# A change to a kernel

A Trainium2 kernel in raw Bass. Each change is traced through the code before it is run; then its result is given, and at the end why.

## The inputs

From the reference program:

~~~python
D_MODEL = 1024
BATCH = 1
SEQ = 512
DEPTH = 2
N_BRANCH = 4
BRANCH_WIDTH = D_MODEL // 2
POOL_WINDOWS = (2, 4, 8, 16)
POOL_GROUPS = len(POOL_WINDOWS)
POOL_GROUP_DIM = BRANCH_WIDTH // POOL_GROUPS
HGRN_HEAD_DIM = 128
HGRN_HEADS = BRANCH_WIDTH // HGRN_HEAD_DIM
HGRN_CHUNK = 64
GMLP_CHUNK = 128
GMLP_GROUPS = 4
GMLP_GROUP_DIM = BRANCH_WIDTH // GMLP_GROUPS
FOX_HEAD_DIM = 128
FOX_HEADS = BRANCH_WIDTH // FOX_HEAD_DIM
FOX_BLOCK = 128
N_IN = BRANCH_WIDTH * (1 + 4 + 2 + 3) + FOX_HEADS
PEER_HEADS = 8
PEER_N_KEYS = 128
PEER_N_EXPERTS = PEER_N_KEYS * PEER_N_KEYS
PEER_TOPK = 16
PEER_QUERY_DIM = 256
PEER_HALF = PEER_QUERY_DIM // 2
PEER_BLOCK = 128
ALPHA = (2.0 * DEPTH) ** 0.25
BETA = (8.0 * DEPTH) ** -0.25
LN_EPS = 1e-5
RMS_EPS = 1e-6
NEG_BIG = -1e30
kernel_name = "hybrid_pool_hgrn2_gmlp_fox_peer_deepnorm"
_drawn_inputs = setup_inputs
def setup_inputs(seed: int = 0) -> dict:
    key = jax.random.key(seed)
    ks = jax.random.split(key, 24)
    f32 = jnp.float32
    L, D, W = DEPTH, D_MODEL, BRANCH_WIDTH
    def nrm(k, shape, scale):
        return jax.random.normal(k, shape, f32) * scale
    return {
        "x": nrm(ks[0], (BATCH, SEQ, D), 1.0),
        "w_in": nrm(ks[1], (L, D, N_IN), D ** -0.5),
        "b_fox_f": nrm(ks[2], (L, FOX_HEADS), 0.1),
        "pool_w": nrm(ks[3], (L, POOL_GROUPS, POOL_GROUP_DIM, POOL_GROUP_DIM), POOL_GROUP_DIM ** -0.5),
        "pool_scale": 1.0 + nrm(ks[4], (L, W), 0.02),
        "hgrn_lb_logits": nrm(ks[5], (L, W), 0.1),
        "hgrn_norm_g": 1.0 + nrm(ks[6], (L, HGRN_HEAD_DIM), 0.02),
        "gmlp_ln_g": 1.0 + nrm(ks[7], (L, W), 0.02),
        "gmlp_ln_b": nrm(ks[8], (L, W), 0.02),
        "gmlp_ws": nrm(ks[9], (L, GMLP_GROUPS, GMLP_CHUNK, GMLP_CHUNK), 0.02),
        "gmlp_bs": 1.0 + nrm(ks[10], (L, GMLP_GROUPS, GMLP_CHUNK), 0.01),
        "w_gate": nrm(ks[11], (L, D, N_BRANCH * D), D ** -0.5),
        "b_gate": nrm(ks[12], (L, N_BRANCH * D), 0.02),
        "w_branch": nrm(ks[13], (L, N_BRANCH, W, D), BETA * W ** -0.5),
        "w_out": nrm(ks[14], (L, D, D), BETA * D ** -0.5),
        "ln1_g": 1.0 + nrm(ks[15], (L, D), 0.02),
        "ln1_b": nrm(ks[16], (L, D), 0.02),
        "peer_wq": nrm(ks[17], (L, D, PEER_HEADS * PEER_QUERY_DIM), D ** -0.5),
        "peer_keys": nrm(ks[18], (L, 2, PEER_HEADS, PEER_N_KEYS, PEER_HALF), PEER_HALF ** -0.5),
        "peer_u": nrm(ks[19], (L, PEER_N_EXPERTS, D), D ** -0.5),
        "peer_v": nrm(ks[20], (L, PEER_N_EXPERTS, D), BETA),
        "ln2_g": 1.0 + nrm(ks[21], (L, D), 0.02),
        "ln2_b": nrm(ks[22], (L, D), 0.02),
    }
def setup_inputs(seed=0):
    import zlib
    import numpy as np
    out = dict(_drawn_inputs(seed))
    spreads = {}
    factors = {'b_fox_f': 3.092,
     'pool_scale': 3.573,
     'hgrn_lb_logits': 8.0,
     'hgrn_norm_g': 4.133,
     'gmlp_ln_g': 29.332,
     'gmlp_ln_b': 29.96,
     'gmlp_bs': 14.59,
     'b_gate': 4.354}
    for name, (base, spread) in spreads.items():
        noise = np.random.default_rng([zlib.crc32(name.encode()), seed]).standard_normal(out[name].shape)
        drawn = base * np.exp(spread * noise) if base else spread * noise
        out[name] = __import__('jax').numpy.asarray(drawn.astype(out[name].dtype))
    for name, factor in factors.items():
        out[name] = (out[name] * factor).astype(out[name].dtype)
    return out
~~~

## The kernel

This version passes the check below. Parts that the changes do not touch are left out, as marked.

~~~python
import math
from contextlib import ExitStack
import concourse.bass as bass
from concourse import mybir
F32 = mybir.dt.float32
F32R = mybir.dt.float32r
U32 = mybir.dt.uint32
ALU = mybir.AluOpType
ACT = mybir.ActivationFunctionType
AX = mybir.AxisListType.X
ds = bass.ds
P = 128
D_MODEL = 1024
SEQ = 512
DEPTH = 2
KT = D_MODEL // P
NT = SEQ // P
# ... lines 18 to 26 left out
RMS_EPS = 1e-6
NEG_BIG = -1e30
LOWEST = -3.0e38
FOX_SCALE = float(P) ** -0.5
LEVELS = (64, 32, 16, 8)
# ... lines 32 to 37 stand in the diff
N_HI, N_HG, N_GV, N_FV = range(4)
W_IN_ORDER = (0, 1, 5, 7, 2, 8, 3, 4, 6, 9)
def make_link(eng, sem, start=0):
    done = [0]
    def link(ins):
        done[0] += 1
        ins.then_inc(sem, 1)
        eng.wait_ge(sem, start + done[0])
    link.done = done
    return link
def as_f32(v):
    return v.bitcast(F32)
def matmul_split(nc, out, lhsT, rhs, first, last):
    (lh, ll), (rh, rl) = lhsT, rhs
    nc.tensor.matmul(out, lh, rl, start=first, stop=False)
    nc.tensor.matmul(out, lh, rh, start=False, stop=False)
    return nc.tensor.matmul(out, ll, rh, start=False, stop=last)
def build_program(nc, a):
    with ExitStack() as whole:
        sems = {}
        def sem(name):
            if name not in sems:
                sems[name] = whole.enter_context(nc.semaphore(name))
            return sems[name]
        def sb(ctx, name, shape, dt=F32):
            return ctx.enter_context(nc.sbuf_tensor(name, shape, dt))
        bank = [whole.enter_context(nc.psum_tensor(f"bank{i}", [P, 512], F32)) for i in range(8)]
        xh = sb(whole, "xT_high", [P, KT, SEQ], F32R)
        xl = sb(whole, "xT_low", [P, KT, SEQ], F32R)
        ident = sb(whole, "ident", [P, P])
        iota_row = sb(whole, "iota_row", [P, P])
# ... lines 69 to 78 left out
        def clear(prefix=""):
            with nc.Block() as block:
                @block.gpsimd
                def _(pool):
                    for name, s in sems.items():
                        if name.startswith(prefix):
                            pool.sem_clear(s)
        def norm_stage(tag, x_tok, load_g, load_b, out_proj=None):
            x_dram = a["out"].rearrange("o (t p) d -> p (o t) d", p=P)
            with ExitStack() as ctx:
# ... lines 89 to 102 left out
                turned = sem(f"ln_turned")
# ... lines 104 to 107 left out
                w_high = sem(f"ln_w_high")
                w_low = sem(f"ln_w_low")
                if out_proj:
                    w_dram, merged = out_proj
                    w_raw = sb(ctx, "wo_raw", [P, 4, D_MODEL])
                    wh = sb(ctx, "wo_high", [P, KT, D_MODEL], F32R)
                    wl = sb(ctx, "wo_low", [P, KT, D_MODEL], F32R)
# ... lines 115 to 163 left out
                        def low(t):
                            for half in range(2):
                                dve.wait_ge(high_done, 2 * t + half + 1)
                                s = (slice(None), slice(4 * half, 4 * half + 4), slice(t * P, (t + 1) * P))
                                nc.vector.tensor_tensor(xl[s], bank[2 * (t % 2) + half][:].rearrange("p (q n) -> p q n", q=4),
                                                        as_f32(xh[s]), ALU.subtract).then_inc(low_done, 1)
# ... lines 170 to 202 left out
                        def high(t):
                            for half in range(2):
                                act.wait_ge(turned, 2 * t + half + 1)
                                nc.scalar.activation(xh[:, 4 * half:4 * half + 4, t * P:(t + 1) * P],
                                                     bank[2 * (t % 2) + half][:].rearrange("p (q n) -> p q n", q=4),
                                                     ACT.Copy).then_inc(high_done, 1)
# ... lines 209 to 310 left out
                        def high(i, b):
                            act.wait_ge(mm_done, 8 * i + 4 * b + 4)
                            for r in range(2):
                                act.wait_ge(loaded[r], 32 * i + 16 * b + 16)
                                nc.scalar.activation(wh[:, b, 4 * r:4 * r + 4, :], raw[:, r], ACT.Copy).then_inc(w_high, 1)
# ... lines 316 to 322 left out
                        def low(i, b):
                            for r in range(2):
                                dve.wait_ge(w_high, 4 * i + 2 * b + r + 1)
                                nc.vector.tensor_tensor(wl[:, b, 4 * r:4 * r + 4, :], raw[:, r], as_f32(wh[:, b, 4 * r:4 * r + 4, :]),
                                                        ALU.subtract).then_inc(w_low, 1)
# ... lines 328 to 333 left out
        with ExitStack() as ctx:
# ... lines 335 to 346 left out
            with nc.Block() as block:
                @block.sync
                def _(sp):
                    sp.dma_start(x_tok[:], a["x"].rearrange("o (t p) d -> p (o t) d", p=P)).then_inc(x_in, 16)
                    sp.dma_start(lbl[:], a["hgrn_lb_logits"]).then_inc(lb_in, 16)
                    sp.wait_ge(x_in, 16)
                    sp.dma_start(a["out"].rearrange("o (t p) d -> p (o t) d", p=P), x_tok[:]).then_inc(x_out0, 16)
                    sp.wait_ge(x_out0, 16)
# ... lines 355 to 390 left out
                def _(pe):
# ... lines 392 to 401 left out
                def _(dve):
# ... lines 403 to 434 left out
                def _(act):
                    act.wait_ge(lb_shift, 1)
                    nc.scalar.activation(lb_exp[:], lbl[:], ACT.Exp).then_inc(lb_expd, 1)
                    for n in range(2 * NT):
                        t, half = n // 2, n % 2
                        act.wait_ge(turned0, n + 1)
                        nc.scalar.activation(xh[:, 4 * half:4 * half + 4, t * P:(t + 1) * P],
                                             bank[n][:].rearrange("p (q n) -> p q n", q=4), ACT.Copy).then_inc(copied0, 1)
        with nc.Fori(0, DEPTH) as layer:
            with ExitStack() as upper:
                with ExitStack() as mix:
                    projT = sb(mix, "projT", [P, 6, 4, SEQ])
                    with ExitStack() as ctx:
                        projN = sb(ctx, "projN", [P, 4, NT, W])
                        ffT = sb(ctx, "ffT", [WT, SEQ])
                        with ExitStack() as c2:
                            w_ff = sb(c2, "w_ff", [P, KT, WT])
                            project_stage("in", lambda n: a["w_in"][layer, n], 3, projT, 2, projN, (w_ff, a["w_ff"][layer], ffT))
                        mixer_stage(nc, a, layer, sb, sem, bank, projT, projN, ffT, ident, lvl_mask, neg_mask, head_sel,
                                    pool_rc, scan_keep, one_minus_lb)
                    x_tok = upper.enter_context(nc.sbuf_tensor("x_tok", [P, NT, D_MODEL], F32, side="right"))
                    merging = ExitStack()
                    merged = merging.enter_context(nc.sbuf_tensor("merged", [P, KT, SEQ], F32, side="right"))
                    merge_stage(nc, a, layer, sb, sem, bank, projT, xh, xl, merged)
                norm_stage("ln1", x_tok, a["ln1_g"][layer].partition_broadcast(P), a["ln1_b"][layer].partition_broadcast(P),
                           out_proj=(a["w_out"][layer], merged))
                merging.close()
                with ExitStack() as ffn:
                    rowT = sb(ffn, "rowT", [P, SEQ])
                    colT = sb(ffn, "colT", [P, SEQ])
                    gateT = sb(ffn, "gateT", [P, SEQ])
                    with ExitStack() as ctx:
# ... lines 467 to 473 stand in the diff
                norm_stage("ln2", x_tok, a["ln2_g"][layer].partition_broadcast(P), a["ln2_b"][layer].partition_broadcast(P))
            clear()
def merge_stage(nc, a, layer, sb, sem, bank, projT, xh, xl, merged):
    KW = KT + WT
    with ExitStack() as ctx:
        brh = sb(ctx, "brh", [P, 2, WT, SEQ], F32R)
        brl = sb(ctx, "brl", [P, 2, WT, SEQ], F32R)
        raw = sb(ctx, "mg_raw", [P, 2, KW, P])
        wh = sb(ctx, "mg_wh", [P, 2, KW, P], F32R)
        wl = sb(ctx, "mg_wl", [P, 2, KW, P], F32R)
        b_gate = sb(ctx, "b_gate", [P, KT, 4])
        gate = sb(ctx, "gate", [P, 2, SEQ])
        prod = sb(ctx, "prod", [P, 2, SEQ])
# ... lines 487 to 489 left out
        w_high = sem("mg_w_high")
        w_low = sem("mg_w_low")
# ... lines 492 to 500 left out
        with nc.Block() as block:
            @block.sync
            def _(sp):
                sp.dma_start(b_gate[:], a["b_gate"][layer]).then_inc(bias_in, 16)
                for m in range(4):
                    def load(n, dt, b):
                        sp.wait_ge(w_low, n + 1)
                        sp.dma_start(raw[:, b], a["w_merge"][layer, m, dt]).then_inc(loaded[b], 16)
                    units(sp, m, load)
            @block.tensor
            def _(pe):
                pe.sem_inc(br_mm, 2)
                for m in range(4):
                    pe.wait_ge(br_low, m + 1)
                    def multiply(n, dt, b):
                        pe.wait_ge(gated, n + 1)
                        pe.wait_ge(w_low, n + 3)
                        for k in range(KT):
                            mm = matmul_split(nc, bank[b][:], (wh[:, b, k, :], wl[:, b, k, :]), (xh[:, k, :], xl[:, k, :]),
                                              k == 0, k == KT - 1)
                        mm.then_inc(gate_mm, 1)
                        pe.wait_ge(prods, n + 1)
                        for k in range(WT):
                            mm = matmul_split(nc, bank[2 + b][:], (wh[:, b, KT + k, :], wl[:, b, KT + k, :]),
                                              (brh[:, m % 2, k, :], brl[:, m % 2, k, :]), k == 0, k == WT - 1)
                        mm.then_inc(br_mm, 1)
                    units(pe, m, multiply)
            @block.scalar
            def _(act):
                act.sem_inc(gated, 2)
                def split_branch(m):
                    if m >= 2:
                        act.wait_ge(br_mm, KT * (m - 1) + 2)
                    nc.scalar.activation(brh[:, m % 2], projT[:, m], ACT.Copy).then_inc(br_high, 1)
                def high(n, b):
                    act.wait_ge(br_mm, n + 1)
                    act.wait_ge(loaded[b], 16 * (n // 2) + 16 if isinstance(n, int) else 8 * (n - b) + 16)
                    nc.scalar.activation(wh[:, b], raw[:, b], ACT.Copy).then_inc(w_high, 1)
# ... lines 539 to 542 left out
                for m in range(4):
                    if m < 3:
                        split_branch(m + 1)
                    def sigmoids(n, dt, b, last=False):
                        act.wait_ge(gate_mm, n + 1)
                        act.wait_ge(prods, n + 1)
                        nc.scalar.activation(gate[:, b, :], bank[b][:], ACT.Sigmoid, bias=b_gate[:, ds(dt, 1), m]).then_inc(gated, 1)
# ... lines 550 to 560 left out
            def _(dve):
                V = nc.vector
                dve.sem_inc(w_low, 2)
                dve.sem_inc(prods, 2)
                dve.sem_inc(added, 2)
                def split_branch(m):
                    dve.wait_ge(br_high, m + 1)
                    V.tensor_tensor(brl[:, m % 2], projT[:, m], as_f32(brh[:, m % 2]), ALU.subtract).then_inc(br_low, 1)
                def low(n, b):
                    dve.wait_ge(w_high, n + 1)
                    V.tensor_tensor(wl[:, b], raw[:, b], as_f32(wh[:, b]), ALU.subtract).then_inc(w_low, 1)
# ... lines 572 to 574 left out
                for m in range(4):
                    if m < 3:
                        split_branch(m + 1)
                    def products(n, dt, b, last=False):
# ... lines 579 to 581 left out
                        if m == 0:
                            V.tensor_tensor(merged[:, ds(dt, 1), :], gate[:, b:b + 1, :], bank[2 + b][:].unsqueeze(1), ALU.mult).then_inc(prods, 1)
                            V.engine_nop().then_inc(added, 1)
                        else:
                            V.tensor_tensor(prod[:, b, :], gate[:, b, :], bank[2 + b][:], ALU.mult).then_inc(prods, 1)
                            dve.wait_ge(prods, n + 3)
                            V.tensor_tensor(merged[:, ds(dt, 1), :], merged[:, ds(dt, 1), :], prod[:, b:b + 1, :], ALU.add).then_inc(added, 1)
                        if not last:
                            low(n + 2, b)
                    if m < 3:
                        units(dve, m, products)
                    else:
                        with dve.Fori(0, KT // 2 - 1) as i:
                            for b in range(2):
# ... lines 596 to 602 stand in the diff
        sc = sb(ctx, "sc", [P, N_LISTS, P])
        sc2 = sb(ctx, "sc2", [P, N_LISTS, P])
        best = sb(ctx, "best", [P, N_LISTS, K])
        best_ix = sb(ctx, "best_ix", [P, N_LISTS, K], U32)
        best_ixf = sb(ctx, "best_ixf", [P, N_LISTS, K])
        cand = sb(ctx, "cand", [P, H, K * K])
        cand2 = sb(ctx, "cand2", [P, H, K * K])
        top = sb(ctx, "top", [P, H, K])
        pos = sb(ctx, "pos", [P, H, K], U32)
# ... lines 612 to 618 stand in the diff
        total = sb(ctx, "total", [P, H])
        keys_in = sem("rt_keys_in")
        scored = sem("rt_scored")
        sc_ready = sem("rt_sc_ready")
        sc_free = sem("rt_sc_free")
        shifted = sem("rt_shifted")
        expd = sem("rt_expd")
        routed = sem("rt_routed")
# ... lines 627 to 688 stand in the diff
                    link(ins)
                    for n in range(N_LISTS):
                        V.max_index(best_ix[:, n, 0:8], best[:, n, 0:8], sc[:, n, :])
                        ins = V.match_replace(sc2[:, n, :], best[:, n, 0:8], sc[:, n, :], LOWEST)
                    link(ins)
                    V.engine_nop().then_inc(sc_free, 1)
# ... lines 695 to 702 left out
                    link(V.tensor_tensor(cand[:].rearrange("p h (i j) -> p h i j", i=K),
                                         pairs[:, :, 0, :].unsqueeze(3).to_broadcast([P, H, K, K]),
                                         pairs[:, :, 1, :].unsqueeze(2).to_broadcast([P, H, K, K]), ALU.add))
                    for h in range(H):
                        ins = V.max(top[:, h, 0:8], cand[:, h, :])
                    link(ins)
                    for h in range(H):
                        V.max_index(pos[:, h, 0:8], top[:, h, 0:8], cand[:, h, :])
                        ins = V.match_replace(cand2[:, h, :], top[:, h, 0:8], cand[:, h, :], LOWEST)
                    link(ins)
                    for h in range(H):
                        ins = V.max(top[:, h, 8:16], cand2[:, h, :])
                    link(ins)
# ... lines 716 to 721 stand in the diff
                    link(V.tensor_scalar(rank[:, 1, :], pf, K - 1, None, ALU.bitwise_and))
                    link(V.tensor_copy(rankf[:], rank[:]))
                    lists = best_ixf[:].rearrange("p (h two) k -> p h two k", two=2)
# ... lines 725 to 734 stand in the diff
                    link(V.tensor_tensor(gate[:], gate[:], total[:].unsqueeze(2).to_broadcast([P, H, K]), ALU.mult))
                    V.engine_nop().then_inc(routed, 1)
def spread_stage(nc, a, sb, sem, bank, iota_row, rowT, colT, gateT):
    STEP = 16
    with ExitStack() as ctx:
        hot_row = sb(ctx, "hot_row", [P, STEP, P])
        hot_col = sb(ctx, "hot_col", [P, STEP, P])
        cols = sb(ctx, "cols", [P, 3, STEP])
        rows = sb(ctx, "rows", [P, STEP // 2])
        stage = sb(ctx, "stage", [P, 2, P, TB])
# ... lines 745 to 750 left out
        with nc.Block() as block:
# ... lines 752 to 757 left out
            def _(pool):
                def body(n, b, q, m):
                    pool.wait_ge(spread, 4 * n + 4)
                    nc.gpsimd.tensor_copy(rows[:], rowT[:, ds(n * STEP + STEP // 2, STEP // 2)])
                    pool.drain()
                    for s in range(STEP // 2):
                        ins = nc.gpsimd.tensor_scalar(hot_row[:, STEP // 2 + s, :], iota_row[:], rows[:, s:s + 1], None, ALU.is_equal)
                        if s % 4 == 3:
                            ins.then_inc(rows_hot, 1)
                steps(pool, body)
            @block.vector
            def _(dve):
                def body(n, b, q, m):
# ... lines 771 to 773 left out
                    nc.vector.tensor_copy(cols[:, 1, :], gateT[:, ds(n * STEP, STEP)]).then_inc(chain, 1)
# ... lines 775 to 784 left out
                dve.sem_inc(cols_hot, 4)
                steps(dve, body)
            @block.tensor
            def _(pe):
                pe.sem_inc(spread, 4)
                def body(n, b, q, m):
                    for g in range(4):
# ... lines 792 to 795 left out
                        for s in range(4):
                            mm = nc.tensor.matmul(bank[g][:, s * P:(s + 1) * P], hot_row[:, 4 * g + s, :], hot_col[:, 4 * g + s, :],
                                                  start=True, stop=True)
                        mm.then_inc(spread, 1)
                steps(pe, body)
            @block.scalar
            def _(act):
                act.sem_inc(kept, 4)
                act.sem_inc(stored[0], 16)
                act.sem_inc(stored[1], 16)
                def body(n, b, q, m):
                    act.wait_ge(stored[b], 16 * m + 16)
                    for g in range(4):
                        act.wait_ge(spread, 4 * n + g + 5)
                        nc.scalar.activation(stage[:, b, :, ds(q * STEP + 4 * g, 4)],
                                             bank[g][:].rearrange("p (t c) -> p c t", t=4), ACT.Copy).then_inc(kept, 1)
                steps(act, body)
            @block.sync
            def _(sp):
                per = 4 * TB // STEP
                with sp.Fori(0, NTB // 2) as m:
                    for b in range(2):
                        sp.wait_ge(kept, (2 * m + b) * per + per + 4)
                        sp.dma_start(a["gates"][:, 2 * m + b], stage[:, b]).then_inc(stored[b], 16)
                for b in range(2):
                    sp.wait_ge(stored[b], 16 * (NTB // 2) + 16)
def experts_stage(nc, a, layer, sb, sem, bank, xh, xl, x_tok):
    V, A = nc.vector, nc.scalar.activation
    H = EC // 2
    with ExitStack() as ctx:
        ur = sb(ctx, "u_raw", [P, EC, KT, P])
        uh = sb(ctx, "u_high", [P, EC, KT, P], F32R)
        ul = sb(ctx, "u_low", [P, EC, KT, P], F32R)
        vr = sb(ctx, "v_raw", [P, EC, D_MODEL])
        vh = sb(ctx, "v_high", [P, EC, D_MODEL], F32R)
        vl = sb(ctx, "v_low", [P, EC, D_MODEL], F32R)
        G = sb(ctx, "G", [P, NTB, EC, TB])
        hid = sb(ctx, "hid", [P, EC, SEQ])
# ... lines 834 to 840 stand in the diff
        v_low = sem("ex_v_low")
        h_mm = sem("ex_h_mm")
        h_act = sem("ex_h_act")
        w_mul = sem("ex_w_mul")
        w_high = sem("ex_w_high")
        w_low = sem("ex_w_low")
# ... lines 847 to 869 stand in the diff
                pe.sem_inc(y_mm, 16)
                def hidden(n):
                    for c in range(EC):
                        pe.wait_ge(h_act, EC * n + c + 1)
                        pe.wait_ge(u_low, EC * n + c + 5)
                        for k in range(KT):
                            mm = matmul_split(nc, bank[c][:], (uh[:, c, k, :], ul[:, c, k, :]), (xh[:, k, :], xl[:, k, :]),
# ... lines 877 to 900 stand in the diff
                def split_u(n, c):
# ... lines 902 to 925 stand in the diff
                dve.sem_inc(v_low, 4)
                dve.sem_inc(w_mul, 4)
                dve.sem_inc(w_low, 4)
                dve.sem_inc(y_add, 8)
                V.tensor_scalar(x_tok[:], x_tok[:], ALPHA, None, ALU.mult).then_inc(scaled, 1)
                dve.wait_ge(scaled, 1)
# ... lines 932 to 973 stand in the diff
    NL = len(LEVELS)
    with ExitStack() as ctx:
        tmp = [sb(ctx, f"tmp{i}", [P, WT, SEQ]) for i in range(2)]
        att = sb(ctx, "att", [P, NT, WT, P])
# ... lines 978 to 1020 left out
        after = ([(("level", i), 2) for i in range(NL + 1)] + [(("keys", 0), 1)] + [(("tile", t), 1) for t in range(NT)]
                 + [(("norm", 0), 2)])
        first_step, at = {}, 0
        for part, count in after:
# ... lines 1025 to 1030 left out
        with nc.Block() as block:
            @block.sync
            def _(sp):
                for name, dst, src in (
# ... lines 1035 to 1039 left out
                    sp.dma_start(dst[:], src).then_inc(params_in[name], 16)
                sp.dma_start(bs_row[:].rearrange("p g t -> p (g t)"),
                             a["gmlp_bs"][layer].partition_broadcast(P)).then_inc(params_in["bs"], 16)
            @block.gpsimd
            def _(pool):
                nc.gpsimd.memset(fones[:], 1.0).then_inc(fones_done, 1)
                pool.wait_ge(params_in["ws"], 16)
                nc.gpsimd.affine_select(out=ws[:], in_=ws[:], compare_op=ALU.is_ge, fill=0.0, base=0,
                                        pattern=[[0, WT], [1, P]], channel_multiplier=-1).then_inc(ws_masked, 1)
# ... lines 1049 to 1060 left out
                def turn(n):
                    pe.wait_ge(fx_p, n + 1)
                    if n:
                        pe.wait_ge(fx_pt, n)
                    for j in range(n % NT + 1):
                        mm = nc.tensor.transpose(bank[6][:, j * P:(j + 1) * P], prob[:, n % 2, j * P:(j + 1) * P], ident[:])
                    mm.then_inc(fx_turned, 1)
# ... lines 1068 to 1222 left out
            def _(dve):
# ... lines 1224 to 1342 left out
                V.tensor_tensor(tmp[0][:], tmp[0][:], k, ALU.mult).then_inc(kd_x, 1)
                dve.wait_ge(kd_e, 2)
                V.tensor_tensor(q, q, cumb, ALU.mult).then_inc(qin_x, 1)
# ... lines 1346 to 1365 left out
                V.tensor_scalar(ss[:], ss[:], 1.0 / P, RMS_EPS, ALU.mult, ALU.add).then_inc(ss_ready, 1)
# ... lines 1367 to 1372 left out
                V.tensor_tensor(tmp[0][:], tmp[0][:], hg, ALU.mult).then_inc(o_normed, 1)
# ... lines 1374 to 1377 left out
def kernel(**inputs):
# ... lines 1379 to 1385 left out
    arrays = {
# ... lines 1387 to 1405 left out
        "peer_u": _layout(i["peer_u"], (L, P, NG, EC, KT, P), (0, 2, 5, 3, 4, 1)),
        "peer_v": _layout(i["peer_v"], (L, P, P, D_MODEL), (0, 1, 2, 3)),
    }
    for n in ("ln1_g", "ln1_b", "ln2_g", "ln2_b"):
        arrays[n] = np.ascontiguousarray(i[n])
# ... lines 1411 to 1416 stand in the diff
    return r.results[0]["out_dram"]
~~~

## The check

Each version is built for the chip and then run in the instruction-level simulator with its race detector on. The run must end, and the outputs must be finite and agree with the reference within bounds. A version can fail by a data race, a semaphore race, a deadlock, NaN or inf, wrong values, a read of memory that it has not written, or a refusal by the build. The simulator fills memory that was never written with NaN and refuses most reads of bytes that still belong to an earlier tile.

## Change 1, to the kernel above

~~~diff
--- before.py
+++ after.py
@@ -32,6 +32,9 @@
 DIAG = 8
 EC = 4
 NG = P // EC
+AHEAD_ROUTE = 2 * NT
+NG_AHEAD = AHEAD_ROUTE
+NG_FULL = NG - NG_AHEAD
 TB = 64
 NTB = SEQ // TB
 T_POOL, T_HQ, T_GU, T_FQ, T_HF, T_FK = range(6)
@@ -467,7 +470,8 @@
                         qT = sb(ctx, "qT", [P, 4, 4, SEQ])
                         clear("pj_")
                         project_stage("pq", lambda n: a["peer_wq"][layer, n], 2, qT)
-                        route_stage(nc, a, layer, sb, sem, bank, qT, ident, iota_row, rowT, colT, gateT)
+                        route_stage(nc, a, layer, sb, sem, bank, qT, (xh, xl), ident, iota_row, rowT, colT, gateT)
+                        clear("ex_")
                     spread_stage(nc, a, sb, sem, bank, iota_row, rowT, colT, gateT)
                 experts_stage(nc, a, layer, sb, sem, bank, xh, xl, x_tok)
                 clear("ln_")
@@ -596,7 +600,60 @@
                                 products(KT * m + 2 * i + b, 2 * i + b, b)
                         for b in range(2):
                             products(KT * m + KT - 2 + b, KT - 2 + b, b, last=True)
-def route_stage(nc, a, layer, sb, sem, bank, qT, ident, iota_row, rowT, colT, gateT):
+class HiddenAhead:
+    def __init__(self, nc, a, layer, ctx, sb, sem, bank, x, first):
+        self.nc, self.a, self.layer, self.bank, self.x, self.first = nc, a, layer, bank, x, first
+        self.ur = sb(ctx, "u_raw", [P, EC, KT, P])
+        self.uh = sb(ctx, "u_high", [P, EC, KT, P], F32R)
+        self.ul = sb(ctx, "u_low", [P, EC, KT, P], F32R)
+        self.hid = sb(ctx, "hid", [P, EC, SEQ])
+        self.u_in = [sem(f"ex_u_in{r}") for r in range(2)]
+        self.h_out = [sem(f"ex_h_out{r}") for r in range(2)]
+        self.u_high = sem("ex_u_high")
+        self.u_low = sem("ex_u_low")
+        self.h_mm = sem("ex_h_mm")
+        self.h_act = sem("ex_h_act")
+    def load(self, sp, n, r):
+        H = EC // 2
+        sp.wait_ge(self.u_low, EC * n + H * r + H)
+        sp.dma_start(self.ur[:, H * r:H * r + H],
+                     self.a["peer_u"][self.layer, NG_FULL + self.first + n, :, H * r:H * r + H]).then_inc(self.u_in[r], 16)
+    def store(self, sp, n, r):
+        H = EC // 2
+        sp.wait_ge(self.h_act, EC * n + H * r + H + 4)
+        sp.dma_start(self.a["hidden"][self.first + n, :, H * r:H * r + H], self.hid[:, H * r:H * r + H]).then_inc(self.h_out[r], 16)
+    def loads_and_stores(self, sp, groups):
+        for r in range(2):
+            self.load(sp, 0, r)
+        with sp.Fori(0, groups - 1) as n:
+            for r in range(2):
+                self.load(sp, n + 1, r)
+            for r in range(2):
+                self.store(sp, n, r)
+        for r in range(2):
+            self.store(sp, groups - 1, r)
+        for r in range(2):
+            sp.wait_ge(self.h_out[r], 16 * groups + 16)
+    def high(self, act, n, c):
+        act.wait_ge(self.u_in[c // (EC // 2)], 16 * n + 16)
+        act.wait_ge(self.h_mm, EC * n + c + 1)
+        self.nc.scalar.activation(self.uh[:, c], self.ur[:, c], ACT.Copy).then_inc(self.u_high, 1)
+    def low(self, pool, n, c):
+        pool.wait_ge(self.u_high, EC * n + c + 1)
+        self.nc.gpsimd.tensor_tensor(self.ul[:, c], self.ur[:, c], as_f32(self.uh[:, c]), ALU.subtract).then_inc(self.u_low, 1)
+    def multiply(self, pe, n, c):
+        xh, xl = self.x
+        pe.wait_ge(self.h_act, EC * n + c + 1)
+        pe.wait_ge(self.u_low, EC * n + c + 5)
+        for k in range(KT):
+            mm = matmul_split(self.nc, self.bank[4 + c][:], (self.uh[:, c, k, :], self.ul[:, c, k, :]), (xh[:, k, :], xl[:, k, :]),
+                              k == 0, k == KT - 1)
+        mm.then_inc(self.h_mm, 1)
+    def gelu(self, act, n, c):
+        act.wait_ge(self.h_mm, EC * n + c + 5)
+        act.wait_ge(self.h_out[c // (EC // 2)], 16 * n + 16)
+        self.nc.scalar.activation(self.hid[:, c, :], self.bank[4 + c][:], ACT.Gelu_apprx_tanh).then_inc(self.h_act, 1)
+def route_stage(nc, a, layer, sb, sem, bank, qT, x, ident, iota_row, rowT, colT, gateT):
     H, K = PEER_HEADS, TOPK
     with ExitStack() as ctx:
         keys = sb(ctx, "keys", [P, N_LISTS, P])
@@ -612,7 +669,6 @@
         rank = sb(ctx, "rank", [P, 2, H * K], U32)
         rankf = sb(ctx, "rankf", [P, 2, H * K])
         hit = sb(ctx, "hit", [P, H * K, K])
-        hit2 = sb(ctx, "hit2", [P, H * K, K])
         row = sb(ctx, "row", [P, PAIRS])
         col = sb(ctx, "col", [P, PAIRS])
         gate = sb(ctx, "pgate", [P, H, K])
@@ -627,62 +683,100 @@
         turned = sem("rt_turned")
         taken = sem("rt_taken")
         chain = sem("rt_chain")
+        ahead = HiddenAhead(nc, a, layer, ctx, sb, sem, bank, x, 0)
+        LEAD = 2
+        def chunks(step, eng, t, start, stop):
+            for j in range(start, stop):
+                step(eng, 2 * t + (LEAD + j) // EC, (LEAD + j) % EC)
         with nc.Block() as block:
             @block.sync
             def _(sp):
                 sp.dma_start(keys[:], a["peer_keys"][layer]).then_inc(keys_in, 16)
+                for r in range(2):
+                    sp.sem_inc(ahead.h_out[r], 16)
+                ahead.loads_and_stores(sp, AHEAD_ROUTE)
+            @block.gpsimd
+            def _(pool):
+                pool.sem_inc(ahead.u_low, 4)
+                with pool.Fori(0, AHEAD_ROUTE) as n:
+                    for c in range(EC):
+                        ahead.low(pool, n, c)
             @block.tensor
             def _(pe):
                 def score(t):
                     for j in range(4):
-                        if t:
-                            pe.wait_ge(sc_ready, 4 * (t - 1) + j + 1)
+                        pe.wait_ge(sc_ready, 4 * t + j + 1)
+                        if j == 3:
+                            pe.wait_ge(taken, 3 * t + 3)
                         for q in range(4):
                             n = 4 * j + q
-                            mm = nc.tensor.matmul(bank[j][:, q * P:(q + 1) * P], qT[:, n // 4, n % 4, t * P:(t + 1) * P],
+                            mm = nc.tensor.matmul(bank[j][:, q * P:(q + 1) * P], qT[:, n // 4, n % 4, ds(t * P, P)],
                                                   keys[:, n, :], start=True, stop=True)
                         mm.then_inc(scored, 1)
-                def turn(t):
+                def turn(t, scores_kept):
                     pe.wait_ge(routed, t + 1)
+                    pe.wait_ge(sc_ready, scores_kept)
                     for j, src in enumerate((row, col, gate)):
-                        if t:
-                            pe.wait_ge(taken, 3 * (t - 1) + j + 1)
                         v = src[:] if j < 2 else src[:].rearrange("p h k -> p (h k)")
-                        nc.tensor.transpose(bank[4 + j][:, 0:P], v, ident[:]).then_inc(turned, 1)
+                        nc.tensor.transpose(bank[3][:, j * P:(j + 1) * P], v, ident[:]).then_inc(turned, 1)
                 pe.sem_inc(turned, 3)
+                pe.sem_inc(ahead.h_mm, 4)
                 pe.wait_ge(keys_in, 16)
                 score(0)
-                for t in range(NT):
-                    if t + 1 < NT:
-                        score(t + 1)
-                    turn(t)
+                for c in range(LEAD):
+                    ahead.multiply(pe, 0, c)
+                with pe.Fori(0, NT - 1) as t:
+                    chunks(ahead.multiply, pe, t, 0, 2)
+                    score(t + 1)
+                    chunks(ahead.multiply, pe, t, 2, 8)
+                    turn(t, 4 * t + 12)
+                chunks(ahead.multiply, pe, NT - 1, 0, 8 - LEAD)
+                turn(NT - 1, 4 * NT + 4)
             @block.scalar
             def _(act):
                 def keep_scores(t):
-                    if t:
-                        act.wait_ge(sc_free, t)
+                    act.wait_ge(sc_free, t + 1)
                     for j in range(4):
                         act.wait_ge(scored, 4 * t + j + 1)
                         nc.scalar.activation(sc[:, 4 * j:4 * j + 4, :].rearrange("p q n -> p (q n)"), bank[j][:],
                                              ACT.Copy).then_inc(sc_ready, 1)
-                keep_scores(0)
-                for t in range(NT):
-                    if t + 1 < NT:
-                        keep_scores(t + 1)
+                def gelu_and_next(act, n, c):
+                    ahead.gelu(act, n, c)
+                    ahead.high(act, n + 1, c)
+                def exponentials(t):
                     act.wait_ge(shifted, t + 1)
                     nc.scalar.activation(gate[:], gate[:], ACT.Exp).then_inc(expd, 1)
+                def keep_pairs(t):
                     for j, dst in enumerate((rowT, colT, gateT)):
                         act.wait_ge(turned, 3 * t + j + 4)
-                        nc.scalar.activation(dst[:, t * P:(t + 1) * P], bank[4 + j][:, 0:P], ACT.Copy).then_inc(taken, 1)
+                        nc.scalar.activation(dst[:, ds(t * P, P)], bank[3][:, j * P:(j + 1) * P], ACT.Copy).then_inc(taken, 1)
+                act.sem_inc(sc_ready, 4)
+                act.sem_inc(taken, 3)
+                act.sem_inc(sc_free, 1)
+                act.sem_inc(ahead.h_act, 4)
+                keep_scores(0)
+                for c in range(EC):
+                    ahead.high(act, 0, c)
+                for c in range(LEAD):
+                    gelu_and_next(act, 0, c)
+                with act.Fori(0, NT - 1) as t:
+                    chunks(gelu_and_next, act, t, 0, 2)
+                    keep_scores(t + 1)
+                    chunks(gelu_and_next, act, t, 2, 6)
+                    exponentials(t)
+                    chunks(gelu_and_next, act, t, 6, 8)
+                    keep_pairs(t)
+                chunks(gelu_and_next, act, NT - 1, 0, 8 - LEAD - EC)
+                chunks(ahead.gelu, act, NT - 1, 8 - LEAD - EC, 8 - LEAD)
+                exponentials(NT - 1)
+                keep_pairs(NT - 1)
             @block.vector
             def _(dve):
                 V = nc.vector
                 with dve.Fori(0, NT) as t:
                     dve.sem_clear(chain)
                     link = make_link(dve, chain)
-                    dve.wait_ge(turned, 3 * t + 3)
-                    link(V.memset(total[:], 0.0))
-                    dve.wait_ge(sc_ready, 4 * t + 4)
+                    dve.wait_ge(sc_ready, 4 * t + 8)
                     link(V.memset(total[:], 0.0))
                     for n in range(N_LISTS):
                         ins = V.max(best[:, n, 0:8], sc[:, n, :])
@@ -716,6 +810,7 @@
                     for h in range(H):
                         ins = V.max_index(pos[:, h, 8:16], top[:, h, 8:16], cand2[:, h, :])
                     link(ins)
+                    dve.wait_ge(turned, 3 * t + 3)
                     V.tensor_tensor(gate[:], top[:], top[:, :, 0:1].to_broadcast([P, H, K]), ALU.subtract).then_inc(shifted, 1)
                     pf = pos[:].rearrange("p h k -> p (h k)")
                     V.tensor_scalar(rank[:, 0, :], pf, 4, None, ALU.logical_shift_right)
@@ -725,10 +820,10 @@
                     for side, dst in enumerate((row, col)):
                         link(V.tensor_tensor(hit[:], rankf[:, side, :].unsqueeze(2).to_broadcast([P, H * K, K]),
                                              iota_row[:, 0:K].unsqueeze(1).to_broadcast([P, H * K, K]), ALU.is_equal))
-                        link(V.tensor_tensor(hit2[:].rearrange("p (h k) j -> p h k j", h=H),
+                        link(V.tensor_tensor(hit[:].rearrange("p (h k) j -> p h k j", h=H),
                                              hit[:].rearrange("p (h k) j -> p h k j", h=H),
                                              lists[:, :, side, :].unsqueeze(2).to_broadcast([P, H, K, K]), ALU.mult))
-                        link(V.tensor_reduce(dst[:], hit2[:], AX, ALU.add))
+                        link(V.tensor_reduce(dst[:], hit[:], AX, ALU.add))
                     dve.wait_ge(expd, t + 1)
                     link(V.tensor_reduce(total[:], gate[:], AX, ALU.add))
                     link(V.reciprocal(total[:], total[:]))
@@ -834,7 +929,9 @@
         wh = sb(ctx, "w_high", [P, 2, EC, SEQ], F32R)
         wl = sb(ctx, "w_low", [P, 2, EC, SEQ], F32R)
         u_in = [sem(f"ex_u_in{r}") for r in range(2)]
-        v_in, G_in = sem("ex_v_in"), sem("ex_G_in")
+        v_in = [sem(f"ex_v_in{r}") for r in range(2)]
+        G_in = sem("ex_G_in")
+        hid_in = sem("ex_hid_in")
         u_high = sem("ex_u_high")
         u_low = sem("ex_u_low")
         v_high = sem("ex_v_high")
@@ -847,23 +944,25 @@
         y_mm = sem("ex_y_mm")
         y_add = sem("ex_y_add")
         scaled = sem("ex_scaled")
-        def in_pairs(eng, body, last):
-            with eng.Fori(0, NG // 2 - 1) as i:
-                for b in range(2):
-                    body(2 * i + b, b)
-            for b in range(2):
-                last(NG - 2 + b, b)
         with nc.Block() as block:
             @block.sync
             def _(sp):
-                with sp.Fori(0, NG) as n:
+                def gates_and_v(n):
+                    sp.wait_ge(w_mul, EC * n + EC)
+                    sp.dma_start(G[:], a["gates"][:, :, ds(n * EC, EC), :]).then_inc(G_in, 16)
+                    for r in range(2):
+                        cols = slice(r * 512, (r + 1) * 512)
+                        sp.wait_ge(v_low, EC * n + 2 * r + 2)
+                        sp.dma_start(vr[:, :, cols], a["peer_v"][layer, :, ds(n * EC, EC), cols]).then_inc(v_in[r], 16)
+                with sp.Fori(0, NG_FULL) as n:
                     for r in range(2):
                         sp.wait_ge(u_low, EC * n + H * r + H)
                         sp.dma_start(ur[:, H * r:H * r + H], a["peer_u"][layer, n, :, H * r:H * r + H]).then_inc(u_in[r], 16)
-                    sp.wait_ge(w_mul, EC * n + EC)
-                    sp.dma_start(G[:], a["gates"][:, :, ds(n * EC, EC), :]).then_inc(G_in, 16)
-                    sp.wait_ge(v_low, EC * n + EC)
-                    sp.dma_start(vr[:], a["peer_v"][layer, :, ds(n * EC, EC), :]).then_inc(v_in, 16)
+                    gates_and_v(n)
+                with sp.Fori(0, NG_AHEAD) as m:
+                    sp.wait_ge(w_low, EC * NG_FULL + EC * m + EC)
+                    sp.dma_start(hid[:], a["hidden"][m]).then_inc(hid_in, 16)
+                    gates_and_v(m + NG_FULL)
             @block.tensor
             def _(pe):
                 pe.sem_inc(h_mm, 4)
@@ -877,24 +976,28 @@
                                               k == 0, k == KT - 1)
                         mm.then_inc(h_mm, 1)
                 def output(n, b):
-                    pe.wait_ge(v_low, EC * n + EC + 4)
                     pe.wait_ge(w_low, EC * n + EC + 4)
                     for j in range(2 * NT):
-                        tok, cols = slice(j // 2 * P, (j // 2 + 1) * P), slice(j % 2 * 512, (j % 2 + 1) * 512)
+                        tok, cols = slice(j % NT * P, (j % NT + 1) * P), slice(j // NT * 512, (j // NT + 1) * 512)
+                        if j % NT == 0:
+                            pe.wait_ge(v_low, EC * n + 2 * (j // NT) + 6)
                         pe.wait_ge(y_add, 8 * n + j + 5)
                         for c in range(EC):
                             mm = matmul_split(nc, bank[4 + j % 4][:], (wh[:, b, c, tok], wl[:, b, c, tok]),
                                               (vh[:, c, cols], vl[:, c, cols]), c == 0, c == EC - 1)
                         mm.then_inc(y_mm, 1)
                 hidden(0)
-                with pe.Fori(0, NG // 2 - 1) as i:
+                with pe.Fori(0, NG_FULL // 2 - 1) as i:
                     hidden(2 * i + 1)
                     output(2 * i, 0)
                     hidden(2 * i + 2)
                     output(2 * i + 1, 1)
-                hidden(NG - 1)
-                output(NG - 2, 0)
-                output(NG - 1, 1)
+                hidden(NG_FULL - 1)
+                output(NG_FULL - 2, 0)
+                output(NG_FULL - 1, 1)
+                with pe.Fori(NG_FULL // 2, NG // 2) as i:
+                    output(2 * i, 0)
+                    output(2 * i + 1, 1)
             @block.scalar
             def _(act):
                 act.sem_inc(h_act, 4)
@@ -902,24 +1005,34 @@
                     act.wait_ge(u_in[c // H], 16 * n + 16)
                     act.wait_ge(h_mm, EC * n + c + 1)
                     A(uh[:, c], ur[:, c], ACT.Copy).then_inc(u_high, 1)
-                def group(n, b, last=False):
+                def group(n, b, ahead=False, last=False):
                     for c in range(EC):
-                        act.wait_ge(h_mm, EC * n + c + 5)
-                        act.wait_ge(w_low, EC * n + c + 1)
-                        A(hid[:, c, :], bank[c][:], ACT.Gelu_apprx_tanh).then_inc(h_act, 1)
-                        if not last:
-                            split_u(n + 1, c)
+                        if not ahead:
+                            act.wait_ge(h_mm, EC * n + c + 5)
+                            act.wait_ge(w_low, EC * n + c + 1)
+                            A(hid[:, c, :], bank[c][:], ACT.Gelu_apprx_tanh).then_inc(h_act, 1)
+                            if not last:
+                                split_u(n + 1, c)
                         if c == 0:
                             act.wait_ge(y_mm, 8 * n + 8)
                         act.wait_ge(w_mul, EC * n + c + 5)
                         A(wh[:, b, c, :], hid[:, c, :], ACT.Copy).then_inc(w_high, 1)
-                    act.wait_ge(v_in, 16 * n + 16)
-                    act.wait_ge(y_mm, 8 * n + 16)
-                    for c in range(EC):
-                        A(vh[:, c, :], vr[:, c, :], ACT.Copy).then_inc(v_high, 1)
+                    for r in range(2):
+                        act.wait_ge(v_in[r], 16 * n + 16)
+                        act.wait_ge(y_mm, 8 * n + NT * r + 12)
+                        for c in range(0, EC, 2):
+                            A(vh[:, c:c + 2, r * 512:(r + 1) * 512], vr[:, c:c + 2, r * 512:(r + 1) * 512],
+                              ACT.Copy).then_inc(v_high, 1)
                 for c in range(EC):
                     split_u(0, c)
-                in_pairs(act, group, lambda n, b: group(n, b, last=(b == 1)))
+                with act.Fori(0, NG_FULL // 2 - 1) as i:
+                    group(2 * i, 0)
+                    group(2 * i + 1, 1)
+                group(NG_FULL - 2, 0)
+                group(NG_FULL - 1, 1, last=True)
+                with act.Fori(NG_FULL // 2, NG // 2) as i:
+                    group(2 * i, 0, ahead=True)
+                    group(2 * i + 1, 1, ahead=True)
             @block.vector
             def _(dve):
                 dve.sem_inc(u_low, 4)
@@ -932,42 +1045,64 @@
                 def split_u(n, c):
                     dve.wait_ge(u_high, EC * n + c + 1)
                     V.tensor_tensor(ul[:, c], ur[:, c], as_f32(uh[:, c]), ALU.subtract).then_inc(u_low, 1)
+                def times_gates(n, c):
+                    h = hid[:, c, :].rearrange("p (q t) -> p q t", t=TB)
+                    V.tensor_tensor(h, h, G[:, :, c, :], ALU.mult).then_inc(w_mul, 1)
+                def weights_low(n, b, c):
+                    dve.wait_ge(w_high, EC * n + c + 1)
+                    V.tensor_tensor(wl[:, b, c, :], hid[:, c, :], as_f32(wh[:, b, c, :]), ALU.subtract).then_inc(w_low, 1)
                 def weigh(n, b, last=False):
                     dve.wait_ge(G_in, 16 * n + 16)
                     for c in range(EC):
-                        h = hid[:, c, :]
                         dve.wait_ge(h_act, EC * n + c + 5)
-                        V.tensor_tensor(h.rearrange("p (q t) -> p q t", t=TB), h.rearrange("p (q t) -> p q t", t=TB),
-                                        G[:, :, c, :], ALU.mult).then_inc(w_mul, 1)
+                        times_gates(n, c)
                         if not last:
                             split_u(n + 1, c)
-                        dve.wait_ge(w_high, EC * n + c + 1)
-                        V.tensor_tensor(wl[:, b, c, :], h, as_f32(wh[:, b, c, :]), ALU.subtract).then_inc(w_low, 1)
-                def add(n):
-                    for j in range(2 * NT):
-                        part = x_tok[:, j // 2, j % 2 * 512:(j % 2 + 1) * 512]
-                        dve.wait_ge(y_mm, 8 * n + j + 17)
-                        dve.wait_ge(y_add, 8 * n + j + 1)
-                        V.tensor_tensor(part, part, bank[4 + j % 4][:], ALU.add).then_inc(y_add, 1)
-                def split_v(n):
-                    for c in range(EC):
-                        dve.wait_ge(v_high, EC * n + c + 1)
-                        V.tensor_tensor(vl[:, c, :], vr[:, c, :], as_f32(vh[:, c, :]), ALU.subtract).then_inc(v_low, 1)
+                        weights_low(n, b, c)
+                def add(n, j):
+                    part = x_tok[:, j % NT, j // NT * 512:(j // NT + 1) * 512]
+                    dve.wait_ge(y_mm, 8 * n + j + 17)
+                    dve.wait_ge(y_add, 8 * n + j + 1)
+                    V.tensor_tensor(part, part, bank[4 + j % 4][:], ALU.add).then_inc(y_add, 1)
+                def split_v(n, r):
+                    cols = slice(r * 512, (r + 1) * 512)
+                    for c in range(0, EC, 2):
+                        dve.wait_ge(v_high, EC * n + 2 * r + c // 2 + 1)
+                        V.tensor_tensor(vl[:, c:c + 2, cols], vr[:, c:c + 2, cols], as_f32(vh[:, c:c + 2, cols]),
+                                        ALU.subtract).then_inc(v_low, 1)
+                def finish(n, more=True):
+                    for r in range(2):
+                        for j in range(NT * r, NT * r + NT):
+                            add(n, j)
+                        if more:
+                            split_v(n + 1, r)
+                def weigh_and_finish(n, b):
+                    dve.wait_ge(G_in, 16 * n + 32)
+                    dve.wait_ge(hid_in, 16 * (n - NG_FULL) + 32)
+                    for j in range(NT):
+                        times_gates(n + 1, j)
+                        add(n, j)
+                    split_v(n + 1, 0)
+                    for j in range(NT, 2 * NT):
+                        weights_low(n + 1, b, j - NT)
+                        add(n, j)
+                    split_v(n + 1, 1)
                 for c in range(EC):
                     split_u(0, c)
                 weigh(0, 0)
-                split_v(0)
-                with dve.Fori(0, NG // 2 - 1) as i:
+                for r in range(2):
+                    split_v(0, r)
+                with dve.Fori(0, NG_FULL // 2 - 1) as i:
                     weigh(2 * i + 1, 1)
-                    add(2 * i)
-                    split_v(2 * i + 1)
+                    finish(2 * i)
                     weigh(2 * i + 2, 0)
-                    add(2 * i + 1)
-                    split_v(2 * i + 2)
-                weigh(NG - 1, 1, last=True)
-                add(NG - 2)
-                split_v(NG - 1)
-                add(NG - 1)
+                    finish(2 * i + 1)
+                weigh(NG_FULL - 1, 1, last=True)
+                finish(NG_FULL - 2)
+                with dve.Fori(NG_FULL // 2 - 1, NG // 2 - 1) as i:
+                    weigh_and_finish(2 * i + 1, 0)
+                    weigh_and_finish(2 * i + 2, 1)
+                finish(NG - 1, more=False)
 def mixer_stage(nc, a, layer, sb, sem, bank, projT, projN, ffT, ident, lvl_mask, neg_mask, head_sel,
                 pool_rc, scan_keep, one_minus_lb):
     V = nc.vector
@@ -1411,6 +1546,7 @@
     nc = bacc.Bacc("TRN2", target_bir_lowering=False, num_devices=1)
     a = {n: nc.dram_tensor(f"{n}_dram", x.shape, mybir.dt.from_np(x.dtype), kind="ExternalInput").ap() for n, x in arrays.items()}
     a["gates"] = nc.dram_tensor("gates_scratch", (P, NTB, P, TB), F32, kind="Internal").ap()
+    a["hidden"] = nc.dram_tensor("hidden_scratch", (NG_AHEAD, P, EC, SEQ), F32, kind="Internal").ap()
     a["out"] = nc.dram_tensor("out_dram", (1, SEQ, D_MODEL), F32, kind="ExternalOutput").ap()
     build_program(nc, a)
     r = run_bass_kernel_spmd(nc, [{f"{n}_dram": x for n, x in arrays.items()}], core_ids=[0])
~~~

### Trace

1. The diff in order.
- Constants: `AHEAD_ROUTE = 8`, `NG_AHEAD = 8`, `NG_FULL = 24` (NG is 32).
- Call site: `route_stage` gets `(xh, xl)`, and `clear("ex_")` follows it.
- `HiddenAhead`: SBUF `ur`, `uh`, `ul`, `hid`; banks 4 to 7; `ex_` semaphores; DRAM `hidden`.
- `route_stage`: `hit2` is gone, transposes move from banks 4 to 6 into bank 3, tiles run in `Fori`, new pool and sync work, changed counts on `sc_ready`, `sc_free`, `taken`, and a moved wait on `turned`.
- `experts_stage`: `v_in` becomes two, `hid_in` is new, V is split by column halves, the last 8 groups read `hidden`.
- DRAM `hidden` of (8, P, 4, 512).

2. Ahead loads and stores. `load(n, r)` waits `u_low >= 4n + 2r + 2`. `u_low` starts at 4 from pool. For n=0 the waits are 2 and 4, both met. For n=1, r=0 the wait is 6, which is chunks 0 and 1 of group 0 split. For n=7, r=1 it is 32 = 4 + 28, all of group 6. `low` follows `high`, so both readers of `ur` are done. `store(n, r)` waits `h_act >= 4n + 2r + 6`, with a start of 4: two gelus for n=0, r=0. The closing wait is `h_out >= 16*8 + 16 = 144`, the start of 16 plus eight stores, so `hidden` has landed before the block ends.

3. Ahead compute. `multiply(n, c)` waits `h_act >= 4n+c+1` and `u_low >= 4n+c+5`. For n=0, c=0 these are 1 (met by the initial 4) and 5 (first split). For n=3, c=2 they are 15 = 4+8+3 and 19 = 4+12+3, both exact. `high` waits `h_mm >= 4n+c+1`, so `uh` is free; `gelu` waits `h_mm >= 4n+c+5` and `h_out >= 16n+16`, so bank and `hid` are ready. The pool subtract touches only SBUF, and GpSimd is barred from PSUM. Exact on every count.

4. Chunk schedule. `LEAD = 2`, so (t, j=0..7) gives groups 2t (c=2,3), 2t+1 (c=0..3), 2t+2 (c=0,1). Last tile t=3, j=0..5 gives groups 6 and 7, ending at c=3. `gelu_and_next` on the last tile covers j=0,1 (group 6, chunks 2 and 3), which splits group 7; plain gelus cover group 7. Every engine sees 32 chunks in the same order.

5. Is the score path safe and live? `sc_ready` starts at 4, and `score(t)` waits `4t+j+1`: t=1, j=0 asks 5, the first copy of tile 0. `keep_scores(t)` waits `sc_free >= t+1`, with one initial increment; t=1 asks 2, which the vector engine gives after reading `sc` of tile 0. That engine waits `sc_ready >= 4t+8`, all four copies. These hold.

6. Bank 3 now has two users. The new guard in `score` is
`if j == 3: pe.wait_ge(taken, 3 * t + 3)`.
`taken` starts at 3 by `act.sem_inc(taken, 3)` and gains 3 in each `keep_pairs`. Values: 3 at start, 6 after `keep_pairs(0)`, 9 after `keep_pairs(1)`, 12 after `keep_pairs(2)`. `score(0)` asks 3, which is met.

7. Trip t=0 of the tensor loop runs `chunks(..., 0, 2)`, `score(t + 1)`, `chunks(..., 2, 8)`, `turn(t, 4 * t + 12)`. Inside `score(1)` banks 0, 1 and 2 pass on `sc_ready` 5, 6, 7. At j=3 the waits are `sc_ready >= 8` and `taken >= 6`. Can `taken` reach 6 there? It needs all three copies of `keep_pairs(0)`. The first waits `turned >= 3*0 + 0 + 4 = 4`. `turned` holds 3 from `pe.sem_inc(turned, 3)`, and its next increment is the first transpose of `turn(0)`. That call stands after `score(1)` in the same tensor queue. The Trainium skill's tensor engine page says matmuls start and complete in program order, with only weight loads pulled ahead; a semaphore wait is not passed by later transposes.

8. Could another order on the scalar engine free it? Its trip t=0 runs `keep_scores(1)` before `exponentials(0)` and `keep_pairs(0)`. `keep_scores(1)` at j=3 waits `scored >= 8`, whose last increment is the bank 3 score of tile 1, which sits behind the same blocked wait. So the scalar engine is stopped as well. The cycle is: tensor at `taken >= 6`, scalar at `scored >= 8`, and `turn(0)` and `keep_pairs(0)` behind them. Even without the scalar stop, step 7 alone closes a cycle. The actual predecessor of the tile 1 scores in bank 3 is the tile 0 score read, already covered by `sc_ready >= 8`; `turn(0)` comes later. Thus the count is one tile too high.

9. Do unseen lines supply `taken`? The printed increments are the initial 3 and `keep_pairs`. The left-out vector lines in the list and candidate section are unchanged from a version whose transposes relied on `taken >= 3(t-1)+j+1` matching exactly one copy each, so an extra increment there would have broken that count. Nothing printed adds one.

10. Vector changes in routing. `hit` is multiplied in place between linked operations, each followed by a wait. `dve.wait_ge(turned, 3*t + 3)` moves down to before the first write of `gate`; `row` and `col` are written later still. `total` is not read by the transposes. No hazard appears.

11. Experts, full groups. `vr` half r waits `v_low >= 4n+2r+2`: n=0 is met by 4, n=1, r=0 asks 6, one half split. `vh` waits `y_mm >= 8n+4r+12`; for n=1, r=0 that is 20 = 16+4, the four outputs using that half. Output j uses token tile j%4 and half j//4, and `add` uses the same pair.

12. Experts, ahead groups. Load m=0 waits `w_low >= 96+4 = 100 = 4 + 4*24`. `weigh_and_finish(23, 0)` asks `hid_in >= 16` and `G_in >= 400`, the 25th gates load. The last call is n=30, asking `hid_in >= 128`, eight loads. Groups 24 to 31 alternate buffers 0 and 1 on all engines. `clear("ex_")` resets every `ex_` semaphore the route used before experts adds its initial values.

13. Space in routing: 56 KiB for the ahead buffers, about 55 for routing, 32 for `qT`, 32 for `xh` and `xl`, 16 for `x_tok`, 6 for the turned rows, 1 for constants, about 198.5 KiB. The other globals are in left-out lines, so the total against about 208 KiB cannot be formed. It stays a smaller chance of refusal.

14. Weighing. The experts changes and ahead counts hold. The bank 3 guard in `score(1)` waits on a copy of a transpose that the same queue issues afterwards, on every schedule, in the first layer and first loop trip, before any output is formed. The forecast is that the run stops there for ever, with a build refusal over space as the only earlier possibility.

Verdict before the run: it deadlocks (chance of passing: 3 in 100).

### Result

The version was refused by the build.

~~~text
AssertionError: a register-held lhsT / LDWEIGHTS address is not supported with float32 operands
  line 473, in build_program: route_stage(nc, a, layer, sb, sem, bank, qT, (xh, xl), ident, iota_row, rowT, colT, gateT)
  line 704, in route_stage: @block.tensor
  line 730, in _: score(t + 1)
  line 713, in score: mm = nc.tensor.matmul(bank[j][:, q * P:(q + 1) * P], qT[:, n // 4, n % 4, ds(t * P, P)],
~~~

## Trying a fix

Line 713 passes qT[:, n // 4, n % 4, ds(t * P, P)] as lhsT. Qualifying score(t + 1), line 730, stands in pe.Fori, so t is a register and the float32 weights get a register-held address. A Python loop on the tensor engine alone makes it static. ahead.multiply has fixed operand addresses.

Steps 6 to 8 also hold: score(1) asks taken >= 6, but taken holds 3 until turn(0), later in that queue. score(t + 1) must wait only for keep_pairs(t - 1), so taken starts at 6.

The move into bank 3 also lets keep_pairs read after one transpose while the next writes that bank, a collision by the Trainium skill's page "PSUM — Partial Sum Buffer". All three copies therefore wait for 3 * t + 6.

~~~diff
--- before.py
+++ after.py
@@ -726,5 +726,5 @@
                 for c in range(LEAD):
                     ahead.multiply(pe, 0, c)
-                with pe.Fori(0, NT - 1) as t:
+                for t in range(NT - 1):
                     chunks(ahead.multiply, pe, t, 0, 2)
                     score(t + 1)
@@ -749,8 +749,8 @@
                 def keep_pairs(t):
                     for j, dst in enumerate((rowT, colT, gateT)):
-                        act.wait_ge(turned, 3 * t + j + 4)
+                        act.wait_ge(turned, 3 * t + 6)
                         nc.scalar.activation(dst[:, ds(t * P, P)], bank[3][:, j * P:(j + 1) * P], ACT.Copy).then_inc(taken, 1)
                 act.sem_inc(sc_ready, 4)
-                act.sem_inc(taken, 3)
+                act.sem_inc(taken, 6)
                 act.sem_inc(sc_free, 1)
                 act.sem_inc(ahead.h_act, 4)
~~~

All score weights now have static addresses. The guard asks 3, 6, 9 and 12; the initial 6, keep_pairs(0) and keep_pairs(1) supply these before they are needed. Each turn issues its three transposes without an inner wait, so the stricter read wait adds no cycle. The build had already passed the routing allocations. Unrolling adds instructions. Left-out lines, later build rules and a semaphore race hidden so far remain the risks, but the counts favour a pass. Chance of passing: 80 in 100.

The patched version was refused by the build.

~~~text
ValueError: Tensor name 'u_raw' already used (TensorDebugInfo(tensor_name='u_raw', format='NHCW', shape=VecI64([128, 4, 8, 128])))
  line 1551, in kernel: build_program(nc, a)
  line 476, in build_program: experts_stage(nc, a, layer, sb, sem, bank, xh, xl, x_tok)
  line 921, in experts_stage: ur = sb(ctx, "u_raw", [P, EC, KT, P])
  line 66, in sb: return ctx.enter_context(nc.sbuf_tensor(name, shape, dt))
~~~

### A second try, on top of the first

The first try removed its refusal: the build now gets through route_stage and reaches experts_stage at line 476. A fault that the first one hid shows; the run has not yet tested the count of taken.

The message says that the tensor name 'u_raw' is already used. HiddenAhead.__init__, added by the change, creates "u_raw" inside route_stage, and line 921 of experts_stage creates it again. The routing context has closed by then, so its space is free, but the name stays taken. "u_high", "u_low" and "hid" stand in both places as well and would be refused next. The repair must give the four ahead buffers names of their own. The class is built once, so one prefix is enough, and the expert stage stays as it is. Equal semaphore names are harmless, because sem returns the existing one.

~~~diff
--- before.py
+++ after.py
@@ -604,8 +604,8 @@
     def __init__(self, nc, a, layer, ctx, sb, sem, bank, x, first):
         self.nc, self.a, self.layer, self.bank, self.x, self.first = nc, a, layer, bank, x, first
-        self.ur = sb(ctx, "u_raw", [P, EC, KT, P])
-        self.uh = sb(ctx, "u_high", [P, EC, KT, P], F32R)
-        self.ul = sb(ctx, "u_low", [P, EC, KT, P], F32R)
-        self.hid = sb(ctx, "hid", [P, EC, SEQ])
+        self.ur = sb(ctx, "ahead_u_raw", [P, EC, KT, P])
+        self.uh = sb(ctx, "ahead_u_high", [P, EC, KT, P], F32R)
+        self.ul = sb(ctx, "ahead_u_low", [P, EC, KT, P], F32R)
+        self.hid = sb(ctx, "ahead_hid", [P, EC, SEQ])
         self.u_in = [sem(f"ex_u_in{r}") for r in range(2)]
         self.h_out = [sem(f"ex_h_out{r}") for r in range(2)]
~~~

Only the debug names of four tensors change; shapes, lifetimes and waits stay. The printed expert buffers keep their sizes, so space should hold as before. The chain of taken now asks 3, 6, 9 and 12 against supplies of 6, 9 and 12, which leaves no cycle. What remains is the first simulated run of the expert loops, with their negative loop offsets such as n - NG_FULL, and any race over left-out lines. The counts recomputed so far hold. Chance of passing: 85 in 100.

The patched version passed the check.

The build and simulated run confirm the two patches together; the patched version was not run on a chip. The cause is cured, with fixed offsets and buffer names of their own. No run tested the new start of `taken` or the later `turned` wait alone. The patch gives up the tensor engine's `Fori` and the overlap of the first copies with later transposes. Copying each `qT` tile into a fixed buffer would be another place to mend; no run tried it.

## Why change 1 failed

By the build's message, a float32 stationary operand needs an address fixed at build time. The kernel before the change met this: it used `t * P:(t + 1) * P` under `for t in range(NT):`. The fault is the `Fori` around `score`, since `ds` of a constant is also a fixed offset.

The second fault was of another kind: a tensor name passed to `nc.sbuf_tensor` as `sb` passes it may be used once in a program, even where the earlier tensor's context has closed. Before the change the four names stood only in `experts_stage`.

On a chip. The build refuses this version, so no program exists and nothing reaches a chip.

The trace in hindsight. No step visited the operand. Step 1 noted that "tiles run in `Fori`", and step 7 walked that loop for waits only. Step 14 then took a space refusal as "the only earlier possibility". Step 1 also listed the new `ur`, `uh`, `ul` and `hid`, but no step compared their tensor names with those in `experts_stage`, which the build refused next. The space that step 13 left open does suffice, since the patched version builds.

Steps 6 to 8 count correctly. Their deadlock is a further fault that no run reached: both refusals came first, and the patched version starts `taken` at 6.

Those steps missed another hazard, also never run alone: with the wait at `3 * t + j + 4`, the first copy can read bank 3 while the second transpose writes it. The PSUM page of the Trainium skill forbids two engines in one bank and quadrant together. Step 4 is loose too: the last tile splits only chunks 2 and 3 of group 7.

To carry over. When a Python loop around matmuls becomes a `Fori`, check whether the stationary operand's address now depends on the loop value and what dtype it has, before counting semaphores. By this build's message, a float32 one is refused. When a change copies a stage's buffers into another stage, compare the tensor names as well.
